# A change to a kernel

A Trainium2 kernel in raw Bass. Each change is traced through the code before it is run; then its result is given, and at the end why.

## The inputs

From the reference program:

~~~python
D_MODEL = 1024
BATCH = 1
SEQ = 512
DEPTH = 2
N_MIXERS = 4
HEAD_DIM = 64
ROPE_THETA = 500000.0
ROT_DIM = HEAD_DIM // 4
Q_BLOCK = 128
A_HEADS = 16
A_KV_HEADS = 4
A_WINDOW = 128
B_HEADS = 16
B_Q_RANK = 384
B_KV_RANK = 256
B_NOPE = 64
B_ROPE = 32
B_V = 64
C_HEADS = 16
C_KV_HEADS = 4
C_CMP_LEN = 32
C_CMP_STRIDE = 16
C_CMP_HIDDEN = 128
C_SEL_LEN = 64
C_N_SEL = 16
C_WINDOW = 512
D_HEADS = 8
D_SUB = 64
M_GROUPS = 4
M_PER_GROUP = 8
M_EXPERTS = M_GROUPS * M_PER_GROUP
M_TOPK = 2
M_HIDDEN = 512
LN_EPS = 1e-5
RMS_EPS = 1e-6
CTX_LEN = 256
GRID_W = 64
EPS = 1e-6
NEG_INF = -1e30
GLA_HEADS = 6
GLA_DK = 32
GLA_DV = 64
GLA_LOWRANK = 16
GLA_TAU = 16.0
GLA_CHUNK = 16
ROPE_BASE = 10000.0
SC_WIDTH = 256
SC_GROUPS = 4
NA_HEADS = 6
NA_DH = 64
NA_WIN_ROWS = 8
NA_WIN_COLS = 16
FFN_DIM = 2816
GLA_QK = GLA_HEADS * GLA_DK
GLA_V = GLA_HEADS * GLA_DV
NA_W = NA_HEADS * NA_DH
MIX_WIDTH = GLA_V + SC_WIDTH + NA_W
_drawn_inputs = setup_inputs
def setup_inputs(seed=0):
    out = dict(first_inputs(seed))
    for name, value in second_inputs(seed + 1).items():
        if name != "x":
            out[name + "_2"] = value
    return out
def setup_inputs(seed=0):
    import zlib
    import numpy as np
    out = dict(_drawn_inputs(seed))
    spreads = {}
    factors = {'a_sinks': 6.532,
     'b_q_norm': 8.0,
     'b_kv_norm': 7.293,
     'gla_wg2_fw_2': 2.717,
     'gla_bg_fw_2': 8.0,
     'gla_wg2_bw_2': 2.858,
     'gla_bg_bw_2': 8.0,
     'gla_norm_g_2': 6.408,
     'sc_conv_b_2': 8.0,
     'na_rpb_2': 64.0,
     'ffn_conv_b_2': 7.059,
     'norm_ffn_g_2': 2.954}
    for name, (base, spread) in spreads.items():
        noise = np.random.default_rng([zlib.crc32(name.encode()), seed]).standard_normal(out[name].shape)
        drawn = base * np.exp(spread * noise) if base else spread * noise
        out[name] = jnp.asarray(drawn.astype(out[name].dtype))
    for name, factor in factors.items():
        out[name] = (out[name] * factor).astype(out[name].dtype)
    return out
~~~

## The kernel

This version passes the check below. Parts that the changes do not touch are left out, as marked.

~~~python
import math
from contextlib import ExitStack
import numpy as np
import concourse.bass as bass
from concourse import mybir
F32 = mybir.dt.float32
F32R = mybir.dt.float32r
I32 = mybir.dt.int32
ALU = mybir.AluOpType
ACT = mybir.ActivationFunctionType
AX_X = mybir.AxisListType.X
P = 128
DM = 1024
KD = DM // P
T = 512
NT = T // P
# ... lines 17 to 19 left out
BANK = 512
NEG = -1e30
DEPTH = 2
ALPHA = (2 * DEPTH) ** 0.25
LN_EPS = 1e-5
# ... lines 25 to 51 left out
    parts = {}
# ... lines 53 to 80 left out
        inv = (1.0 / (f32(500000.0) ** (np.arange(rot // 2, dtype=f32) * f32(2.0 / rot)))).astype(f32)
        table(name, tok[:, :, None].astype(f32) * inv)
    nf = GLA_DK // 4
    inv = (f32(10000.0) ** (-np.arange(nf, dtype=f32) / nf)).astype(f32)
    row, c = (tok // GRID_W).astype(f32), (tok % GRID_W).astype(f32)
# ... lines 86 to 91 left out
class Order:
    def __init__(self, eng, sem):
        self.eng, self.sem, self.n = eng, sem, 0
    def done(self, ins):
        self.n += 1
        ins.then_inc(self.sem, 1)
        self.eng.wait_ge(self.sem, self.n)
class Program:
    def __init__(self, nc, ins, out):
        self.nc, self.ins, self.out = nc, ins, out
# ... lines 102 to 113 left out
    def sbuf(self, ctx, name, shape, dt=F32):
        self.uid += 1
        return ctx.enter_context(self.nc.sbuf_tensor(f"{name}_{self.uid}", shape, dt))
# ... lines 117 to 120 left out
        nc, sem = self.nc, self.Sems(self, name)
# ... lines 122 to 124 left out
            def _(sp):
                for dst, src in pairs[0::2]:
                    sp.dma_start(dst, src).then_inc(loaded_sp, 16)
                sp.wait_ge(loaded_sp, 16 * len(pairs[0::2]))
            @block.scalar
            def _(act):
                for dst, src in pairs[1::2]:
                    act.dma_start(dst, src).then_inc(loaded_act, 16)
                if len(pairs) > 1:
                    act.wait_ge(loaded_act, 16 * len(pairs[1::2]))
        self.end(sem)
    def transpose(self, name, groups, beside=None, loads=None):
        nc, sem = self.nc, self.Sems(self, name)
        turned, out_v, out_a, aside = sem("turned"), sem("out_v"), sem("out_a"), sem("aside")
# ... lines 139 to 146 left out
            def _(pe):
                for g, (srcs, dst, _, _) in enumerate(groups):
                    if g >= banks:
                        pe.wait_ge(out_a if g % 2 else out_v, (g - banks) // 2 + 1)
                    at = 0
                    for s in srcs:
                        n = s.shape[0]
                        ins = pe.transpose(psum_of(g)[:, at:at + n], s, ident[0:n, 0:n])
                        at += n
                    ins.then_inc(turned, 1)
            @block.vector
            def _(dve):
                for g in range(0, len(groups), 2):
                    srcs, dst, scale, bias = groups[g]
                    dve.wait_ge(turned, g + 1)
                    if scale is None:
                        dve.tensor_copy(dst, psum_of(g)).then_inc(out_v, 1)
                    elif bias is None:
                        dve.tensor_scalar(dst, psum_of(g), scale, None, ALU.mult).then_inc(out_v, 1)
                    else:
                        dve.tensor_scalar(dst, psum_of(g), scale, bias, ALU.mult, ALU.add).then_inc(out_v, 1)
            @block.scalar
            def _(act):
                for g in range(1, len(groups), 2):
                    srcs, dst, scale, bias = groups[g]
                    act.wait_ge(turned, g + 1)
                    if scale is None:
                        act.copy(dst, psum_of(g)).then_inc(out_a, 1)
                    elif bias is None:
                        act.activation(dst, psum_of(g), ACT.Copy, scale=scale).then_inc(out_a, 1)
                    else:
                        act.activation(dst, psum_of(g), ACT.Identity, bias=bias, scale=scale).then_inc(out_a, 1)
            if beside is not None:
                @block.gpsimd
                def _(pool):
                    beside(pool, aside)
            if loads is not None:
                @block.sync
                def _(sp):
                    loads(sp)
        self.end(sem)
    def split(self, name, parts):
        nc, sem = self.nc, self.Sems(self, name)
# ... lines 190 to 192 left out
            def _(act):
                for src, high, low in parts:
                    act.copy(high, src).then_inc(high_done, 1)
            @block.vector
            def _(dve):
                for n, (src, high, low) in enumerate(parts):
                    dve.wait_ge(high_done, n + 1)
                    dve.tensor_tensor(low, src, high.bitcast(F32), ALU.subtract)
        self.end(sem)
    def stream(self, name, X, K, blocks, convolution=None, ahead=None):
        nc, sem = self.nc, ahead["sem"] if ahead else self.Sems(self, name)
        R, S, banks = 4, 2, 8
        ntok = X.shape[2]
# ... lines 206 to 208 left out
        out_v, out_a, step, parted = sem("out_v"), sem("out_a"), sem("step"), sem("parted")
        taps_in, conv_step = sem("taps_in"), sem("conv_step")
        ctx = ExitStack()
        W = ahead["W"] if ahead else self.sbuf(ctx, "w_raw", [P, R, BANK])
        WS = [self.sbuf(ctx, n, [P, S, BANK], F32R) for n in ("w_high", "w_low")]
        XS = [self.sbuf(ctx, n, [P, S, ntok], F32R) for n in ("x_high", "x_low")]
# ... lines 215 to 220 left out
        turn = [sum(1 for h in range(g) if by_act[h] == by_act[g]) for g in range(len(jobs))]
# ... lines 222 to 251 left out
        with nc.Block() as block:
            @block.sync
            def _(sp):
                def tile(c, k, n, rest, turns):
                    src, w = blocks[c][0], blocks[c][1]
                    if ahead and c == 0 and isinstance(k, int) and k < peeled:
                        return
                    sp.wait_ge(low, n + 1)
                    sp.dma_start(W[:, rest, 0:w], src[:, bass.ds(k * w, w)]).then_inc(raw_in[rest], 16)
                def load_taps(c, k):
                    if c == 0 and k == K - 1 and convolution is not None:
                        sp.dma_start(convolution[1][:, :, :], convolution[2]).then_inc(taps_in, 16)
                tiles(sp, tile, load_taps)
# ... lines 265 to 368 left out
            def _(pe):
                def tile(c, k, n, rest, turns):
# ... lines 371 to 373 left out
                    def products(g, rest, stop):
                        by_weights = blocks[c][2]
                        _, (a, b), (x, y), _, _ = jobs[g]
                        for first, second in ((0, 0), (0, 1), (1, 0)):
                            st, mv = (WS[first], XS[second]) if by_weights else (XS[first], WS[second])
# ... lines 379 to 401 left out
    def weights_ahead(self, W, name):
        sem = self.Sems(self, name)
        return {"sem": sem, "W": W, "raw_in": [sem(f"raw_in{r}") for r in range(4)], "loaded": sem("loaded"), "loads": 0}
    def peeled(self, K):
        return K if K < 8 else (K % 4 or 4)
    def first_tiles(self, ahead, block, K, loads=()):
        def issue(sp):
            for k in range(min(4, self.peeled(K))):
                sp.dma_start(ahead["W"][:, k, 0:block[1]], block[0][:, k * block[1]:(k + 1) * block[1]]).then_inc(
                    ahead["raw_in"][k], 16)
            for dst, src in loads:
                sp.dma_start(dst, src).then_inc(ahead["loaded"], 16)
        return issue
    def first_weights(self, ahead, blocks):
        def issue(sp):
            units = [(b, k) for b in blocks for k in b[2]]
            for u, (b, k) in enumerate(units[0:4]):
# ... lines 419 to 425 stand in the diff
        w_high, w_low, used, turned, x_high, x_low, out_v, out_a, step, loaded, last_done = (sem(n) for n in (
            "w_high", "w_low", "used", "turned", "x_high", "x_low", "out_v", "out_a", "step", "loaded", "last_done"))
        ctx = ExitStack()
        K = len(sources)
        W = ahead["W"] if ahead else self.sbuf(ctx, "w_raw", [P, R, BANK])
        WS = [self.sbuf(ctx, n, [P, S, BANK], F32R) for n in ("w_high", "w_low")]
        tmp = self.sbuf(ctx, "gated", [P, BANK])
        given = not isinstance(sources, list)
        if given:
            XS = sources
            K = XS[0].shape[1]
        else:
            XS = [self.sbuf(ctx, n, [P, K, ntok], F32R) for n in ("x_high", "x_low")]
        ident = self.const("ident")
        units = [(c, i, k) for c, b in enumerate(blocks) for i, k in enumerate(b[2])]
        U, C = len(units), len(blocks)
# ... lines 442 to 445 left out
        turn = [sum(1 for h in range(g) if by_act[h] == by_act[g]) for g in range(len(jobs))]
# ... lines 447 to 468 left out
        def psum_of(g):
            return self.ps[:, g % 8, 0:blocks[jobs[g][0]][1]]
# ... lines 471 to 475 left out
            return [p for p in range(len(pieces)) if pieces[p][0] == k or pieces[p][0] in late]
# ... lines 477 to 483 stand in the diff
                    start["first"](sp)
                for u, (c, i, k) in enumerate(units):
                    if ahead and u < R:
                        if u == R - 1:
                            for dst, at in loads:
                                sp.dma_start(dst, at).then_inc(loaded, 16)
                        continue
                    if u >= R:
                        sp.wait_ge(w_low, u - R + 1)
# ... lines 493 to 496 left out
                    sp.dma_start(W[:, u % R, 0:w], src[:, at * w:(at + 1) * w]).then_inc(raw_in[u % R], 16)
                    if start:
                        start["between"](sp, u)
                    if u == min(R, U) - 1:
                        for dst, at in loads:
                            sp.dma_start(dst, at).then_inc(loaded, 16)
# ... lines 503 to 627 left out
        return (src, n, ks, [(t, out(t), leave(t)) for t in range(tiles)])
# ... lines 629 to 631 left out
        nc, sem = self.nc, self.Sems(self, name)
# ... lines 633 to 636 left out
        ctx = ExitStack()
# ... lines 638 to 645 left out
        S = [self.ps[:, 0:2, :].rearrange("p b n -> p (b n)"), self.ps[:, 2:4, :].rearrange("p b n -> p (b n)")]
# ... lines 647 to 756 left out
        nc, sem = self.nc, self.Sems(self, name)
        scored, masked, shifted, exps, sunk = (sem(n) for n in ("scored", "masked", "shifted", "exps", "sunk"))
        turned, out_v, out_a, mixed, left, step = (sem(n) for n in (
            "turned", "out_v", "out_a", "mixed", "left", "step"))
        aside = sem("aside")
# ... lines 762 to 769 left out
        turn = [sum(1 for v in range(u) if by_dve[v] == by_dve[u]) for u in range(U)]
        ctx = ExitStack()
# ... lines 772 to 779 left out
        S = lambda u: bank((u % SLOTS) * (2 if wide else 1), nk[u])
        TP = lambda u: bank(4 + u % TURNS, nk[u])
        O = lambda g: self.ps[:, 6 + g % 2, 0:len(groups[g][0]) * dv]
        of = lambda u, kind: stat[:, units[u][0] % 4, kind, units[u][1]:units[u][1] + 1]
        row = lambda g, kind: stat[:, g % 4, kind, 0:len(groups[g][0])]
# ... lines 785 to 906 left out
                def _(sp):
                    loads(sp)
            if beside is not None:
                @block.gpsimd
                def _(pool):
                    beside(pool, aside)
        ctx.close()
        self.end(sem)
    def norm(self, name, tiles, kind, eps, loads=(), issue=None):
        nc, sem = self.nc, self.Sems(self, name)
        stats, roots, scales, step, loaded = (sem(n) for n in ("stats", "roots", "scales", "step", "loaded"))
        normed, gained, biased = sem("normed"), sem("gained"), sem("biased")
        ctx = ExitStack()
# ... lines 920 to 922 left out
        mv = self.sbuf(ctx, "mv", [P, n, 4])
        inv = self.sbuf(ctx, "inv", [P, n, 2])
        eps_t = self.sbuf(ctx, "eps", [P, 1])
# ... lines 926 to 930 left out
                def _(sp):
                    for dst, src in loads:
                        sp.dma_start(dst, src).then_inc(loaded, 16)
                    if issue:
                        issue(sp)
# ... lines 936 to 970 left out
            def _(act):
                act.wait_ge(stats, 1)
                act.activation(mv[:, :, 3], mv[:, :, 2], ACT.Sqrt, bias=eps_t[:, :]).then_inc(roots, 1)
                act.wait_ge(scales, 1)
                for i, (src, dst, gain, bias) in enumerate(tiles):
                    if not by_act[i]:
                        continue
                    if kind == "rms":
                        act.activation(dst, src, ACT.Copy, scale=inv[:, i, 0:1]).then_inc(normed, 1)
                    else:
                        act.activation(dst, src, ACT.Identity, bias=inv[:, i, 1:2],
                                       scale=inv[:, i, 0:1]).then_inc(normed, 1)
            @block.gpsimd
            def _(pool):
                if biases:
                    pool.wait_ge(loaded, 16 * len(loads))
                    for i, (src, dst, gain, bias) in enumerate(tiles[:-1]):
                        pool.wait_ge(gained, i + 1)
                        pool.tensor_tensor(dst, dst, bias, ALU.add).then_inc(biased, 1)
                    pool.wait_ge(biased, n - 1)
# ... lines 991 to 993 left out
        nc, sem = self.nc, self.Sems(self, name)
        step = sem("step")
        with nc.Block() as block:
            @block.vector
            def _(dve):
                order = Order(dve, step)
                for x1, x2, cos, sin, t1, t2, t3 in jobs:
                    order.done(dve.tensor_tensor(t1, x2, sin, ALU.mult))
                    order.done(dve.tensor_tensor(t2, x1, sin, ALU.mult))
                    order.done(dve.tensor_tensor(t3, x1, cos, ALU.mult))
                    order.done(dve.tensor_tensor(x1, t3, t1, ALU.subtract))
                    order.done(dve.tensor_tensor(t3, x2, cos, ALU.mult))
                    order.done(dve.tensor_tensor(x2, t3, t2, ALU.add))
        self.end(sem)
    def norm_turn(self, name, tiles, kind, eps, loads=(), combine=None, finish=None, turn=None, beside=None, issue=None):
        nc, sem = self.nc, self.Sems(self, name)
        n = len(tiles)
        y_in = [sem(f"y_in{t}") for t in range(n)] if combine else []
        weighted, stats, roots, scales, normed, turned, step, loaded, prepared, out_v, out_a, highs, lows, aside = (
            sem(x) for x in ("weighted", "stats", "roots", "scales", "normed", "turned", "step", "loaded", "prepared",
                             "out_v", "out_a", "highs", "lows", "aside"))
        summed, centred, squared = (sem(x) for x in ("summed", "centred", "squared"))
        ctx = ExitStack()
        bn = self.sbuf(ctx, "bn", [P, n, 12])
        mv = self.sbuf(ctx, "mv", [P, n, 4])
        inv = self.sbuf(ctx, "inv", [P, n, 2])
        eps_t = self.sbuf(ctx, "eps", [P, 1])
# ... lines 1021 to 1038 left out
        with nc.Block() as block:
            if loads or combine:
                @block.sync
                def _(sp):
                    if combine:
                        for t in range(n):
                            sp.dma_start(YT[:, t], Y[t * 2 * P:(t + 1) * 2 * P].rearrange(
                                "(p r) d -> p r d", r=2)).then_inc(y_in[t], 16)
                    for dst, src in loads:
                        sp.dma_start(dst, src).then_inc(loaded, 16)
                    if issue:
                        issue(sp)
            @block.vector
            def _(dve):
                order = Order(dve, step)
                def statistics(t):
                    src = tiles[t][0]
                    if combine:
# ... lines 1057 to 1059 left out
                        order.done(dve.scalar_tensor_tensor(out=src, in0=YT[:, t, 1, :], scalar=weight[:, t, 1:2],
                                                            in1=src, op0=ALU.mult, op1=ALU.add,
                                                            accum_out=mv[:, t, 2:3]))
# ... lines 1063 to 1073 left out
                def scale(t):
# ... lines 1075 to 1080 left out
                    ins_.then_inc(scales, 1)
                def finish_rows(t):
                    if t == 0:
                        dve.wait_ge(loaded, 16 * len(loads))
                    dve.wait_ge(turned if turn else normed, t + 1)
                    order.done(dve.tensor_tensor(tiles[t][1], tiles[t][1], finish[0], ALU.mult))
                    order.done(dve.tensor_tensor(tiles[t][1], tiles[t][1], finish[1], ALU.add))
                def lower(i):
                    dve.wait_ge(highs, i + 1)
                    high = part_of(turn["XS"][0], i)
                    dve.tensor_tensor(part_of(turn["XS"][1], i), part_of(turn["XT"], i), high.bitcast(F32),
                                      ALU.subtract).then_inc(lows, 1)
                order.done(dve.memset(eps_t[:, :], eps))
                for t in range(n):
                    statistics(t)
                    if t >= 1:
                        scale(t - 1)
                    if t == 1 and turn and "prepare" in turn:
                        dve.wait_ge(loaded, 16 * len(loads))
# ... lines 1100 to 1106 stand in the diff
                    if by_dve[i]:
                        evac(dve, i)
                    if i >= 2 and "XS" in turn:
                        lower(i - 2)
                if turn and "XS" in turn:
                    lower(len(items) - 2)
                    lower(len(items) - 1)
                if finish:
                    for t in range(n - 1 if combine else 0, n):
                        finish_rows(t)
            @block.scalar
            def _(act):
                def weigh(t):
                    act.wait_ge(y_in[t], 16)
                    act.activation(YT[:, t, 0, :], YT[:, t, 0, :], ACT.Copy, scale=weight[:, t, 0:1]).then_inc(weighted, 1)
                def normalise(t):
                    src, dst = tiles[t]
                    act.wait_ge(scales, t + 1)
                    if kind == "rms":
                        act.activation(dst, src, ACT.Copy, scale=inv[:, t, 0:1]).then_inc(normed, 1)
                    else:
                        act.activation(dst, src, ACT.Identity, bias=inv[:, t, 1:2],
                                       scale=inv[:, t, 0:1]).then_inc(normed, 1)
# ... lines 1130 to 1134 left out
                for t in range(n):
                    if combine and t + 1 < n:
                        weigh(t + 1)
                    if combine:
                        act.wait_ge(centred, t + 1)
                        act.activation(YT[:, t, 0, :], tiles[t][0], ACT.Square, bias=mv[:, t, 0:1],
                                       accum_out=mv[:, t, 1:2]).then_inc(squared, 1)
# ... lines 1142 to 1144 left out
                    act.activation(mv[:, t, 3:4], mv[:, t, 1:2], ACT.Sqrt, bias=eps_t[:, :],
                                   scale=1.0 / DM if combine else 1.0).then_inc(roots, 1)
# ... lines 1147 to 1165 left out
            if turn:
                @block.tensor
                def _(pe):
                    for t in range(n):
                        part = [i for i, (a, b, _, _) in enumerate(turn["parts"]) if a <= t < b][0]
                        first = turn["parts"][part][0]
                        pe.wait_ge(normed, t + 1)
# ... lines 1173 to 1179 left out
                    if "logits" in turn:
                        w = turn["logits"][1]
                        m = w.shape[2]
                        pe.wait_ge(loaded, 16 * len(loads))
                        for k in range(KD):
                            pe.wait_ge(out_v if by_dve[k] else out_a, count[k])
                            for t in range(n):
                                ins_ = pe.matmul(self.ps[:, 0, t * m:(t + 1) * m], turn["XT"][:, k, t * P:(t + 1) * P],
# ... lines 1188 to 1190 left out
            if beside is not None:
                @block.gpsimd
                def _(pool):
# ... lines 1194 to 1203 stand in the diff
            if XT is not None:
                turn = {"XT": XT, "parts": [(0, NT, columns[:, 0, :], columns[:, 1, :])]}
                if XS is not None:
                    turn["XS"] = XS
            if logits is not None:
# ... lines 1209 to 1215 stand in the diff
            for a in range(0, tiles, 4):
                b = min(a + 4, tiles)
                groups.append(([X[:, t, k * P:(k + 1) * P] for t in range(a, b)],
                               XT[:, k, at + a * P:at + b * P],
                               None if scale is None else scale[:, k:k + 1],
                               None if bias is None else bias[:, k:k + 1]))
        self.transpose(name, groups, beside)
    def start_loads(self, sem, columns):
        ins, H = self.ins, self.H
# ... lines 1225 to 1227 left out
        def first(sp):
            sp.dma_start(self.consts[:, 0:P], ins["consts"][:, 0:P]).then_inc(ident_in, 16)
            piece(sp, 0)
        def piece(sp, q):
            c = slice(q * 2 * P, (q + 1) * 2 * P)
            sp.dma_start(H[:, :, c], tiled(ins["x"])[:, :, c]).then_inc(x_in[q], 16)
# ... lines 1234 to 1238 left out
            sp.dma_start(self.C[:, :, :], tiled(ins["ctx"])).then_inc(rest_in, 16)
# ... lines 1240 to 1243 left out
        def done(sp):
            sp.wait_ge(rest_in, 48)
        return {"first": first, "between": between, "rest": rest, "arrived": arrived, "done": done}
    def window_layer(self, columns):
        ins, H = self.ins, self.H
# ... lines 1249 to 1280 left out
        nc, sem = self.nc, self.Sems(self, "a_heads")
        roped, k_high, k_low, q_high, q_low, turned, out_v, out_a, step = (sem(n) for n in (
            "roped", "k_high", "k_low", "q_high", "q_low", "turned", "out_v", "out_a", "step"))
# ... lines 1284 to 1306 left out
                def _(pe):
                    for n in range(NT * PER_TILE):
                        t, g = n // PER_TILE, n % PER_TILE
                        if g == 0:
                            pe.wait_ge(k_low, 2 * t + 2)
                        if g == KG:
                            pe.wait_ge(q_low, t + 1)
                        if n >= 8:
                            pe.wait_ge(out_v if by_dve(n - 8) else out_a, outs(n - 8))
                        for i in range(per):
                            ins_ = pe.transpose(bank(n)[:, i * P:(i + 1) * P], source(t, g, i), ident)
                        ins_.then_inc(turned, 1)
# ... lines 1319 to 1388 left out
        return [("turn", [X[:, t, k * P:(k + 1) * P] for t in range(tiles)]) for k in range(KD)]
# ... lines 1390 to 1397 left out
        ex = {"sem": self.Sems(self, f"e{layer}")}
        ex["raw_in"] = [ex["sem"](f"raw_in{r}") for r in range(RAW)]
        for n in ("gathered", "high", "low", "listed"):
            ex[n] = ex["sem"](n)
# ... lines 1402 to 1414 left out
        src = self.ins[f"moe_{('gate', 'up', 'down')[m]}"]
# ... lines 1416 to 1427 left out
        nc, ins, H = self.nc, self.ins, self.H
# ... lines 1429 to 1459 left out
                def _(sp):
                    sp.dma_start(self.rows.rearrange("(t p) d -> p t d", p=P), H[:, :, :]).then_inc(rows_out, 16)
                    for v in range(RAW):
                        self.load_unit(sp, ex, layer, v, 0)
                    sp.wait_ge(rows_out, 16)
                @block.gpsimd
                def _(pool):
                    pool.wait_ge(rows_out, 16)
                    pool.wait_ge(cleared, 6)
                    pool.wait_ge(tokens_listed, 1)
                    pool.tensor_copy(ex["gidx"][:, :], cm["tokens"][:, 0:1]).then_inc(ex["listed"], 1)
                    pool.wait_ge(ex["listed"], 1)
                    self.gather(pool, ex)
# ... lines 1473 to 1508 left out
                    order.done(dve.tensor_tensor(cm["weight"][:, :, 0], gw[:, :], first[:, :], ALU.mult))
                    order.done(dve.tensor_tensor(cm["weight"][:, :, 1], cm["weight"][:, :, 0], e21[:, :], ALU.mult))
# ... lines 1511 to 1589 left out
        nc, ins = self.nc, self.ins
        Y = self.Y[layer]
# ... lines 1592 to 1595 left out
            sem, raw_in, gathered, listed = ex["sem"], ex["raw_in"], ex["gathered"], ex["listed"]
# ... lines 1597 to 1905 left out
    def latent_layer(self, parts):
        ins, H, nc = self.ins, self.H, self.nc
        with ExitStack() as outer:
            O = self.sbuf(outer, "o_rows", [P, NT, DM])
            W = self.sbuf(outer, "w_raw", [P, 4, BANK])
            with ExitStack() as ctx:
# ... lines 1912 to 1914 left out
                Q = self.sbuf(ctx, "q", [P, NT, B_HEADS * B_DQ])
                KR = self.sbuf(ctx, "k_rope", [P, NT, B_ROPE])
                with ExitStack() as c2:
                    C = O[:, :, :].rearrange("p t d -> p (t d)")[:, 0:NT * B_DOWN].rearrange("p (t d) -> p t d", t=NT)
                    split = B_QR
                    gq, gkv = self.sbuf(c2, "gq", [P, B_QR]), self.sbuf(c2, "gkv", [P, B_KVR])
                    with ExitStack() as c3:
                        XT = heads[:, 0:KD, :]
                        XS = [self.sbuf(c3, n, [P, KD, T], F32R) for n in ("x_high", "x_low")]
                        down = [self.token_block(src, n, NT, range(KD), lambda t, a=a, n=n: C[:, t, a:a + n],
                                                 lambda t: ("copy", None))
# ... lines 1926 to 1934 stand in the diff
                                           lambda t, c=c: Q[:, t, c * BANK:(c + 1) * BANK],
                                           lambda t: ("copy", B_DQ ** -0.5))
# ... lines 1937 to 1958 left out
                with ExitStack() as c2:
                    K = self.sbuf(c2, "k", [P, 2, B_HEADS, B_DQ])
# ... lines 1961 to 1979 left out
        nc, sem = self.nc, self.Sems(self, "b_heads")
        nope, rope_in, roped, turned, out_v, out_a, step = (sem(n) for n in (
            "nope", "rope_in", "roped", "turned", "out_v", "out_a", "step"))
# ... lines 1983 to 1994 left out
            def _(pool):
                for t in range(NT):
                    if t >= 2:
                        pool.wait_ge(turned, (t - 2) * PER_TILE + B_HEADS // per)
                    pool.tensor_copy(K[:, t % 2, :, B_NOPE:], KR[:, t, :].unsqueeze(1).broadcast_to(
                        [P, B_HEADS, B_ROPE])).then_inc(rope_in, 1)
                pool.wait_ge(rope_in, NT)
# ... lines 2002 to 2058 left out
        nc, sem = self.nc, self.Sems(self, name)
# ... lines 2060 to 2062 left out
            def _(dve):
                for dst, src in pairs[0::2]:
                    dve.tensor_copy(dst, src).then_inc(by_v, 1)
                dve.wait_ge(by_v, len(pairs[0::2]))
            @block.gpsimd
            def _(pool):
                for dst, src in pairs[1::2]:
                    pool.tensor_copy(dst, src).then_inc(by_p, 1)
                if len(pairs) > 1:
                    pool.wait_ge(by_p, len(pairs[1::2]))
        self.end(sem)
# ... lines 2074 to 2080 stand in the diff
        BT = self.sbuf(ctx, "b_adaT", [P, DEPTH, 6 * KD])
        WR = self.sbuf(ctx, "w_raw", [P, R, UNIT])
        def load(sp, n):
            sp.dma_start(WR[:, n % R, :], ins["w_ada"][n // 2][:, n % 2 * UNIT:(n % 2 + 1) * UNIT]).then_inc(
# ... lines 2085 to 2099 stand in the diff
            cleared, back_clear, selected, silu, c_high, c_low = (sem(n) for n in (
                "cleared", "back_clear", "selected", "silu", "c_high", "c_low"))
            high, low, used, rows_out = (sem(n) for n in ("high", "low", "used", "rows_out"))
            folded, added, turned, out = (sem(n) for n in ("folded", "added", "turned", "out"))
            parted = [sem(f"parted{q}") for q in range(2 * DEPTH)]
            back_in = [sem(f"back_in{layer}") for layer in range(DEPTH)]
            stored = sem("stored")
            CR, BT, WR = mod["CR"], mod["BT"], mod["WR"]
            CP = self.sbuf(ctx, "c_silu", [P, KD, 2])
            CS = self.sbuf(ctx, "c_split", [P, KD, P], F32R)
            select = self.sbuf(ctx, "select", [LOW_AT + 2, 2])
            WS = [self.sbuf(ctx, n, [P, S, UNIT], F32R) for n in ("w_high", "w_low")]
# ... lines 2112 to 2117 stand in the diff
            with nc.Block() as block:
                @block.sync
                def _(sp):
                    def part(q):
                        layer, piece = q // 2, q % 2
                        sp.wait_ge(rows_out, (q + 1) * (PER // 2))
                        for w, first in enumerate((0, LOW_AT)):
                            sp.dma_start(self.mod_parts[layer, w][:, piece * (NM // 2):(piece + 1) * (NM // 2)],
                                         rows[first:first + 2, q % 2, :]).then_inc(parted[q], 16)
                    def back_parts(layer, pieces):
# ... lines 2128 to 2130 left out
                        n = JK // 2 * pieces
                        for w in range(2):
# ... lines 2133 to 2139 stand in the diff
                            part(0)
                        if n == 2 * PER + PER // 2 + 4:
# ... lines 2142 to 2145 left out
                    for layer in range(DEPTH):
                        sp.wait_ge(out, layer + 1)
                        sp.dma_start(self.mod[layer].rearrange("v (j p) -> (v j) p", p=P), final[:, layer, :]).then_inc(
                            stored, 16)
                    sp.wait_ge(stored, 16 * DEPTH)
                @block.scalar
                def _(act):
                    def leave(c):
                        act.wait_ge(used, 2 * c + 2)
# ... lines 2155 to 2160 stand in the diff
                    act.wait_ge(cleared, 1)
                    act.copy(CS[:, :, 0:2], CP[:, :, :]).then_inc(c_high, 1)
                    for n in range(2 * BLOCKS):
                        act.wait_ge(raw_in[n % R], 16 * (n // R + 1))
# ... lines 2165 to 2170 stand in the diff
                    leave(BLOCKS - 1)
                @block.vector
                def _(dve):
                    def low_of(n):
                        dve.wait_ge(high, n + 1)
                        if n >= S:
                            dve.wait_ge(used, n - S + 1)
# ... lines 2178 to 2189 stand in the diff
                                      ALU.add).then_inc(selected, 1)
# ... lines 2191 to 2202 stand in the diff
                        pe.wait_ge(back_in[layer], 64)
                        for w in range(2):
# ... lines 2205 to 2245 left out
    def modulated(self, name, layer, which, XT, tiles, beside=None, XS=None, issue=None):
        nc, ins = self.nc, self.ins
# ... lines 2248 to 2266 left out
    def gate_rows(self, ctx, layer, part, vectors):
        G = self.sbuf(ctx, "gates", [P, vectors, DM])
        return G, [(G[:, v, :], self.mod[layer][v:v + 1, part * DM:(part + 1) * DM].broadcast_to([P, DM]))
                   for v in range(vectors)]
    def mixer_layer(self, layer):
        nc, ins = self.nc, self.ins
        last = layer == DEPTH - 1
        upd = NT if last else NTT
        with ExitStack() as outer:
            MX = self.sbuf(outer, "mixT", [P, KD, T + TC])
            UG = self.sbuf(outer, "u_gla", [P, NTT, 2 * QK + GV + 2 * GLA_LR])
            UR = self.sbuf(outer, "u_r", [P, upd, GV])
# ... lines 2279 to 2383 left out
        nc, ins = self.nc, self.ins
# ... lines 2385 to 2399 left out
                def _(sp):
                    sp.dma_start(W2[:, :], ins["gla_wg2"][layer]).then_inc(weights_in, 16)
                    loads(sp)
                    sp.wait_ge(weights_in, 16)
                @block.gpsimd
                def _(pool):
                    beside(pool, aside)
# ... lines 2407 to 2436 left out
                def _(act):
                    for g in (1, 3):
                        act.wait_ge(turned, g + 1)
                        lower_rank(act.copy, g).then_inc(low_a, 1)
                    for t in range(0, NTT, 2):
                        act.wait_ge(absolute, t + 2)
                        act.activation(G[:, t:t + 2, :], G[:, t:t + 2, :], ACT.Exp).then_inc(exps, 1)
                    for t in range(0, NTT, 2):
                        act.wait_ge(exps, t // 2 + 1)
                        act.activation(G[:, t:t + 2, :], G[:, t:t + 2, :], ACT.Ln, bias=1.0).then_inc(logs, 1)
# ... lines 2447 to 2494 left out
                def _(sp):
                    sp.dma_start(gain[:, :], self.ins["gla_norm_g"][layer:layer + 1, :].broadcast_to(
                        [P, GLA_DV])).then_inc(gain_in, 16)
                    sp.wait_ge(gain_in, 16)
                @block.gpsimd
                def _(pool):
                    pool.memset(QB[:, :, :, :, :], 0.0).then_inc(cleared, 1)
                    pool.wait_ge(cleared, 1)
# ... lines 2503 to 2610 left out
                sem(n) for n in ("updates", "up_out_v", "up_out_a", "zeroed", "blocked", "scanned", "scored", "masked",
                                 "mixed", "out_done", "turned", "rows_done"))
# ... lines 2613 to 2828 left out
        nc, ins = self.nc, self.ins
# ... lines 2830 to 2875 left out
                def _(sp):
                    sp.dma_start(CV[:, :, :, :], ins["ffn_conv"][layer]).then_inc(taps_in, 16)
                    def load(f):
                        sp.wait_ge(low, f + 1)
                        sp.dma_start(W[:, :], ins["ffn_w_up"][bass.ds(f + layer * NF, 1)].rearrange(
                            "e p n -> p (e n)")).then_inc(raw_in, 16)
                    with sp.Fori(0, NF // 2 - 1) as i:
                        for b in range(2):
                            load(i * 2 + (1 + b))
                    load(NF - 1)
                    sp.wait_ge(low, NF + 1)
                    following(sp)
# ... lines 2888 to 2958 left out
    def finish(self):
# ... lines 2960 to 2964 left out
    def build(self):
        nc = self.nc
        with ExitStack() as ctx:
            self.ps = ctx.enter_context(nc.psum_tensor("banks", [P, 8, BANK], F32))
            self.const_at, table = constant_columns()
            self.consts = ctx.enter_context(nc.sbuf_tensor("consts", [P, table.shape[1]], F32))
            self.H = ctx.enter_context(nc.sbuf_tensor("H", [P, NT, DM], F32))
            self.C = C = ctx.enter_context(nc.sbuf_tensor("C", [P, NTC, DM], F32))
            self.sinks = ctx.enter_context(nc.sbuf_tensor("sinks", [P, A_HEADS], F32))
            self.rows = nc.dram_tensor("token_rows", (T, DM), F32).ap()
            self.Y = [nc.dram_tensor(f"expert_rows{i}", (2 * T, DM), F32).ap() for i in range(DEPTH)]
            self.mod = [nc.dram_tensor(f"mod_rows{i}", (2, 6 * DM), F32).ap() for i in range(DEPTH)]
            self.mod_parts = nc.dram_tensor("mod_parts", (DEPTH, 2, 2, 6 * DM), F32).ap()
            self.MC = ctx.enter_context(nc.sbuf_tensor("MC", [P, DEPTH, 2 * 6 * KD], F32))
            self.window_layer(table.shape[1])
            with ExitStack() as c2:
                self.latent_layer(self.moe_layer(c2, 0))
# ... lines 2982 to 2989 stand in the diff
        for layer in range(DEPTH):
# ... lines 2991 to 3059 left out
~~~

## The check

Each version is built for the chip and then run in the instruction-level simulator with its race detector on. The run must end, and the outputs must be finite and agree with the reference within bounds. A version can fail by a data race, a semaphore race, a deadlock, NaN or inf, wrong values, a read of memory that it has not written, or a refusal by the build. The simulator fills memory that was never written with NaN and refuses most reads of bytes that still belong to an earlier tile.

## Change 1, to the kernel above

~~~diff
--- before.py
+++ after.py
@@ -419,7 +419,7 @@
                 at = k - min(b[2])
                 sp.dma_start(ahead["W"][:, u, 0:b[1]], b[0][:, at * b[1]:(at + 1) * b[1]]).then_inc(ahead["raw_in"][u], 16)
         return issue
-    def fused_stream(self, name, sources, ntok, blocks, loads=(), ahead=None, start=None):
+    def fused_stream(self, name, sources, ntok, blocks, loads=(), ahead=None, start=None, beside=None):
         R, S = 4, 4
         nc, sem = self.nc, ahead["sem"] if ahead else self.Sems(self, name)
         raw_in = ahead["raw_in"] if ahead else [sem(f"raw_in{r}") for r in range(R)]
@@ -477,7 +477,12 @@
         def leaves_after(u):
             return [g for c in range(C - 1) if u == min(begin[c + 1] - 1 + S, U - 1)
                     for g in range(first_job[c], first_job[c + 1])]
+        aside = sem("aside") if beside else None
         with nc.Block() as block:
+            if beside is not None:
+                @block.gpsimd
+                def _(pool):
+                    beside(pool, aside)
             @block.sync
             def _(sp):
                 if start:
@@ -1100,7 +1105,7 @@
                         turn["prepare"](dve, order)
                         dve.sem_inc(prepared, 1)
                 scale(n - 1)
-                if combine:
+                if combine and finish:
                     for t in range(n - 1):
                         finish_rows(t)
                 for i in range(len(items)):
@@ -1194,10 +1199,9 @@
                     beside(pool, aside)
         ctx.close()
         self.end(sem)
-    def layer_norm(self, name, i, j, XT=None, combine=None, XS=None, logits=None, issue=None):
+    def layer_norm(self, name, i, j, XT=None, combine=None, XS=None, logits=None, issue=None, rows=None):
         with ExitStack() as ctx:
-            g = self.sbuf(ctx, "gain", [P, DM])
-            b = self.sbuf(ctx, "bias", [P, DM])
+            g, b = rows or (self.sbuf(ctx, "gain", [P, DM]), self.sbuf(ctx, "bias", [P, DM]))
             columns = self.sbuf(ctx, "columns", [P, 2, KD])
             row = lambda a: a[i, j:j + 1, :].broadcast_to([P, DM])
             turn = None
@@ -1209,7 +1213,7 @@
                 turn["logits"] = logits
             self.norm_turn(name, [(self.H[:, t, :], self.H[:, t, :]) for t in range(NT)], "ln", LN_EPS,
                            ([] if logits is None else [logits[2]]) + [(columns[:, :, :], self.ins["ln_columns"][i, j]), (g[:, :], row(self.ins["ln_g"])),
-                            (b[:, :], row(self.ins["ln_b"]))], combine, (g[:, :], b[:, :]), turn, None, issue)
+                            (b[:, :], row(self.ins["ln_b"]))], combine, None if rows else (g[:, :], b[:, :]), turn, None, issue)
     def transpose_rows(self, name, X, tiles, XT, scale=None, bias=None, at=0, beside=None):
         groups = []
         for k in range(KD):
@@ -1926,9 +1930,15 @@
                                 for src, a, n in ((ins["b_w_down_q"], 0, split),
                                                   (ins["b_w_down_kv"], split, B_DOWN - split))]
                         down_ahead = self.weights_ahead(W, "b_down")
+                        rows = [Q[:, t, 0:DM] for t in range(2)]
+                        def finish_rows(pool, done):
+                            order = Order(pool, done)
+                            for t in range(NT):
+                                order.done(pool.tensor_tensor(H[:, t, :], H[:, t, :], rows[0][:, :], ALU.mult))
+                                order.done(pool.tensor_tensor(H[:, t, :], H[:, t, :], rows[1][:, :], ALU.add))
                         self.layer_norm("m0_ln", 0, 1, XT, parts + (KV[:, :, :].rearrange("p t (r d) -> p t r d", r=2),), XS,
-                                        None, self.first_weights(down_ahead, down))
-                        self.fused_stream("b_down", tuple(XS), T, down, (), down_ahead)
+                                        None, self.first_weights(down_ahead, down), rows)
+                        self.fused_stream("b_down", tuple(XS), T, down, (), down_ahead, None, finish_rows)
                     NC = (B_QR + B_KVR) // P
                     kq = B_QR // P
                     up = [self.token_block(ins["b_w_uq"][c], BANK, NT, range(kq),
@@ -2074,7 +2084,7 @@
     def modulation_buffers(self, ctx):
         ins = self.ins
         sem = self.Sems(self, "mod")
-        R, UNIT = 9, KD * BANK // 2
+        R, UNIT = 6, KD * BANK // 2
         raw_in = [sem(f"raw_in{u}") for u in range(R)]
         c_in, bias_in = sem("c_in"), sem("bias_in")
         CR = self.sbuf(ctx, "c_columns", [P, KD, 2])
@@ -2085,15 +2095,15 @@
                 raw_in[n % R], 16)
         def first(sp):
             sp.dma_start(CR[:, :, :], ins["c_columns"]).then_inc(c_in, 16)
-            sp.dma_start(BT[:, :, :], ins["b_adaT"]).then_inc(bias_in, 16)
             for n in range(R):
                 load(sp, n)
+            sp.dma_start(BT[:, :, :], ins["b_adaT"]).then_inc(bias_in, 16)
         return {"sem": sem, "R": R, "UNIT": UNIT, "raw_in": raw_in, "c_in": c_in, "bias_in": bias_in,
                 "CR": CR, "BT": BT, "WR": WR, "load": load, "first": first}
-    def modulation(self, mod):
+    def modulation(self, mod, parts):
         nc = self.nc
         NM, JK, LOW_AT = 6 * DM, 6 * KD, 32
-        BLOCKS, S, R, UNIT = DEPTH * NM // BANK, 4, mod["R"], mod["UNIT"]
+        BLOCKS, S, R, UNIT = DEPTH * NM // BANK, 3, mod["R"], mod["UNIT"]
         PER = BLOCKS // DEPTH
         with ExitStack() as ctx:
             sem, raw_in, c_in, bias_in = (mod[n] for n in ("sem", "raw_in", "c_in", "bias_in"))
@@ -2112,6 +2122,16 @@
             rows = self.sbuf(ctx, "mod_rows", [LOW_AT + 2, 2, NM // 2])
             back = self.sbuf(ctx, "mod_tiles", [2 * JK, DEPTH, 2, P])
             final = self.sbuf(ctx, "mod_final", [2 * JK, DEPTH, P])
+            Y, weight = parts
+            FIRST, STEP = 7, 3
+            y_in = [sem(f"y_in{t}") for t in range(NT)]
+            rows_in, weighted, centred, squared, roots, scales, normed, sums_step, rows_step = (sem(n) for n in (
+                "rows_in", "weighted", "centred", "squared", "roots", "scales", "normed", "sums_step", "rows_step"))
+            YT = self.sbuf(ctx, "y", [P, NT, 2, DM])
+            mv = self.sbuf(ctx, "mv", [P, NT, 4])
+            inv = self.sbuf(ctx, "inv", [P, NT, 2])
+            eps_t = self.sbuf(ctx, "eps", [P, 1])
+            gain, bias = (self.sbuf(ctx, n, [P, DM]) for n in ("gain", "bias"))
             ident = self.const("ident")
             sums = lambda layer: self.ps[:, 4 + layer, 0:2 * JK]
             at_row = lambda c: rows[:, c // (PER // 2) % 2, c % (PER // 2) * BANK:(c % (PER // 2) + 1) * BANK]
@@ -2133,7 +2153,15 @@
                             for v in range(2):
                                 sp.dma_start(back[v * JK:v * JK + n, layer, w, :], self.mod_parts[layer, w][
                                     v, 0:n * P].rearrange("(j p) -> j p", p=P)).then_inc(back_in[layer], 16)
+                    mod["first"](sp)
                     for n in range(R, 2 * BLOCKS):
+                        t, step = divmod(n - (FIRST - 1), STEP)
+                        if 0 <= t < NT and step == 0:
+                            sp.dma_start(YT[:, t], Y[t * 2 * P:(t + 1) * 2 * P].rearrange(
+                                "(p r) d -> p r d", r=2)).then_inc(y_in[t], 16)
+                        if n == FIRST + STEP:
+                            for dst, src in ((gain, self.ins["ln_g"]), (bias, self.ins["ln_b"])):
+                                sp.dma_start(dst[:, :], src[1, 1:2, :].broadcast_to([P, DM])).then_inc(rows_in, 16)
                         sp.wait_ge(low, n - R + 1)
                         mod["load"](sp, n)
                         if n == PER + PER // 2 + 4:
@@ -2155,6 +2183,22 @@
                         if c >= PER and c % (PER // 2) == 0:
                             act.wait_ge(parted[c // (PER // 2) - 2], 32)
                         act.copy(at_row(c)[0:LOW_AT + 2], self.ps[0:LOW_AT + 2, c % 4, :]).then_inc(rows_out, 1)
+                    def combine(t, step):
+                        if step == 0:
+                            act.wait_ge(y_in[t], 16)
+                            act.activation(YT[:, t, 0, :], YT[:, t, 0, :], ACT.Copy,
+                                           scale=weight[:, t, 0:1]).then_inc(weighted, 1)
+                        elif step == 1:
+                            act.wait_ge(centred, t + 1)
+                            act.activation(YT[:, t, 0, :], self.H[:, t, :], ACT.Square, bias=mv[:, t, 0:1],
+                                           accum_out=mv[:, t, 1:2]).then_inc(squared, 1)
+                            act.wait_ge(squared, t + 1)
+                            act.activation(mv[:, t, 3:4], mv[:, t, 1:2], ACT.Sqrt, bias=eps_t[:, :],
+                                           scale=1.0 / DM).then_inc(roots, 1)
+                        else:
+                            act.wait_ge(scales, t + 1)
+                            act.activation(self.H[:, t, :], self.H[:, t, :], ACT.Identity, bias=inv[:, t, 1:2],
+                                           scale=inv[:, t, 0:1]).then_inc(normed, 1)
                     act.wait_ge(c_in, 16)
                     act.activation(CP[:, :, :], CR[:, :, :], ACT.Silu).then_inc(silu, 1)
                     act.wait_ge(silu, 1)
@@ -2165,6 +2209,9 @@
                         if n >= S:
                             act.wait_ge(used, n - S + 1)
                         act.copy(WS[0][:, n % S, :], WR[:, n % R, :]).then_inc(high, 1)
+                        t, step = divmod(n - FIRST, STEP)
+                        if 0 <= t < NT:
+                            combine(t, step)
                         if n >= 4 and n % 2 == 0:
                             leave(n // 2 - 2)
                     leave(BLOCKS - 2)
@@ -2178,12 +2225,29 @@
                         dve.tensor_tensor(WS[1][:, n % S, :], WR[:, n % R, :], WS[0][:, n % S, :].bitcast(F32),
                                           ALU.subtract).then_inc(low, 1)
                     def finish(layer):
+                        dve.wait_ge(bias_in, 16)
                         dve.wait_ge(folded, layer + 1)
                         for v in range(2):
                             dve.tensor_tensor(self.MC[:, layer, v * JK:(v + 1) * JK], sums(layer)[:, v * JK:(v + 1) * JK],
                                               BT[:, layer, :], ALU.add).then_inc(added, 1)
                         dve.wait_ge(turned, layer + 1)
                         dve.tensor_copy(final[:, layer, :], self.ps[0:2 * JK, 6 + layer, 0:P]).then_inc(out, 1)
+                    order = Order(dve, sums_step)
+                    def combine(t, step):
+                        src = self.H[:, t, :]
+                        if step == 0:
+                            dve.wait_ge(weighted, t + 1)
+                            order.done(dve.scalar_tensor_tensor(out=src, in0=src, scalar=ALPHA, in1=YT[:, t, 0, :],
+                                                                op0=ALU.mult, op1=ALU.add))
+                            order.done(dve.scalar_tensor_tensor(out=src, in0=YT[:, t, 1, :], scalar=weight[:, t, 1:2],
+                                                                in1=src, op0=ALU.mult, op1=ALU.add,
+                                                                accum_out=mv[:, t, 2:3]))
+                            dve.tensor_scalar(mv[:, t, 0:1], mv[:, t, 2:3], -1.0 / DM, None, ALU.mult).then_inc(centred, 1)
+                        elif step == 1:
+                            dve.wait_ge(roots, t + 1)
+                            order.done(dve.reciprocal(inv[:, t, 0:1], mv[:, t, 3:4]))
+                            dve.scalar_tensor_tensor(out=inv[:, t, 1:2], in0=mv[:, t, 0:1], scalar=1.0,
+                                                     in1=inv[:, t, 0:1], op0=ALU.mult, op1=ALU.mult).then_inc(scales, 1)
                     dve.memset(CS[:, :, :].bitcast(F32), 0.0).then_inc(cleared, 1)
                     dve.memset(back[:, :, :, :], 0.0).then_inc(back_clear, 1)
                     dve.tensor_tensor(select[:, :], ident[0:LOW_AT + 2, 0:2], ident[0:LOW_AT + 2, LOW_AT:LOW_AT + 2],
@@ -2191,12 +2255,23 @@
                     dve.wait_ge(c_high, 1)
                     dve.tensor_tensor(CS[:, :, LOW_AT:LOW_AT + 2], CP[:, :, :], CS[:, :, 0:2].bitcast(F32),
                                       ALU.subtract).then_inc(c_low, 1)
-                    dve.wait_ge(bias_in, 16)
+                    order.done(dve.memset(eps_t[:, :], LN_EPS))
                     for n in range(2 * BLOCKS):
                         low_of(n)
+                        t, step = divmod(n - FIRST, STEP)
+                        if 0 <= t < NT:
+                            combine(t, step)
                         if n == 3 * PER + 4:
                             finish(0)
                     finish(1)
+                @block.gpsimd
+                def _(pool):
+                    order = Order(pool, rows_step)
+                    pool.wait_ge(rows_in, 32)
+                    for t in range(NT):
+                        pool.wait_ge(normed, t + 1)
+                        order.done(pool.tensor_tensor(self.H[:, t, :], self.H[:, t, :], gain[:, :], ALU.mult))
+                        order.done(pool.tensor_tensor(self.H[:, t, :], self.H[:, t, :], bias[:, :], ALU.add))
                 @block.tensor
                 def _(pe):
                     def fold(layer):
@@ -2982,8 +3057,7 @@
             with ExitStack() as c2:
                 parts = self.moe_layer(c2, 1)
                 mod = self.modulation_buffers(c2)
-                self.layer_norm("m1_ln", 1, 1, None, parts, None, None, mod["first"])
-                self.modulation(mod)
+                self.modulation(mod, parts)
             self.second_block()
             self.finish()
     def second_block(self):
~~~

### Trace

1. Hunks in order.
 - `fused_stream` gains `beside`, a semaphore `aside` and a Pool body.
 - `norm_turn` runs its early `finish_rows` only when `finish` is set.
 - `layer_norm` takes `rows` for gain and bias, and then passes `finish=None`.
 - `latent_layer` puts `rows` in `Q` and finishes H on Pool during b_down.
 - The modulation ring goes from R=9 to 6 and S from 4 to 3. `bias_in` moves later, and the m1 layer norm is woven into `modulation` on SP, ACT, DVE and Pool, with new YT, mv, inv, eps, gain and bias.
 - `build` drops the m1 `layer_norm` call.

2. Space in `modulation`. UNIT = 8*512/2 = 2048 fp32 = 8192 bytes. WR falls from 73728 to 49152 bytes, and the two WS from 65536 to 49152, so 40960 bytes are released. Added: YT 4*2*1024*4 = 32768, gain and bias 8192, mv 64, inv 32, eps 4, which is 41060. Net growth is 100 bytes before padding. The full total needs the width of `consts` and what `moe_layer` leaves in `c2`, which are left out; the growth is small.

3. Do gain and bias fit in `Q`? Its row is B_HEADS*B_DQ = 16*(64+32) = 1536, and `Q[:, t, 0:DM]` takes 1024 for t=0,1. They are SBUF fp32, legal for Pool. `Q` is filled by the up-projection blocks, whose outputs are `Q[:, t, c * BANK:...]`, after b_down. The b_down outputs go to `C`, a view of O, and YT is in KV. No overlap appears.

4. Which wait goes with the skipped `finish_rows`? Its t=0 call did `dve.wait_ge(loaded, 16 * len(loads))`, ahead of DVE's `evac`, which scales by `columns`. With `finish=None` and no "prepare", no DVE wait on `loaded` is printed in this path. However, the old non-combine form ran `range(n - 1 if combine else 0, n)` after the evacuations, so that general form cannot rely on this wait before `evac`. The body of `evac` (lines 1021 to 1038) and ACT's part (1147 to 1165) are left out. The printed lines show neither a missing wait nor the closing one; this stays a residual risk. Such a wait covers 48, hence also the two row DMAs that Pool reads in the next block.

5. Pool in b_down. H is normalised in place on ACT in m0_ln and read there by PE's transposes; the block ends before b_down. b_down is given `tuple(XS)`, so its matmuls do not read H. Each pair on Pool goes through `order.done`, which waits on `aside` after each instruction, so the add follows the multiply. The last wait is for 8.

6. SP order in `modulation`. BLOCKS = 2*6144/512 = 24, so 48 units. `first` issues CR, units 0 to 5, then BT. At n=6, t=0, step=0: YT[0] is issued before `wait_ge(low, 1)`. YT[1], [2], [3] go at n=9, 12, 15, and gain and bias at n=10. Each `y_in[t]` has one DMA and one wait for 16. `rows_in` gets two and is waited at the full 32, as the Trainium skill's DMA page demands for landed data.

7. Weave, t=0. ACT n=7 copies slot 7%3=1, raises `high` to 8, then waits `y_in[0]` and weights YT[0,0]. DVE n=7 makes low 8, waits `weighted` 1, forms the two sums into H with `order.done`, then `centred`. ACT n=8 raises `high` to 9 before waiting `centred` 1; Square and Sqrt follow, with `squared` between. DVE n=8 needs `high` 9, already given, then `roots` 1, reciprocal, `scales` 1. ACT n=9 raises `high` to 10, waits `scales` 1, and normalises. Every wait looks back to a step that precedes the other engine's block. Middle t=1 uses n=10 to 12 and the last t=3 uses 16 to 18, all below 48. No cycle.

8. Same-engine hazards. The Trainium skill's VectorE page warns that a DVE read straight after a write can be stale without a semaphore. The accumulator `mv[:, t, 2:3]` is read after `order.done`; `inv[:, t, 0:1]` likewise. `mv[:, t, 0:1]` is read again on DVE after `roots`, which ACT raises only after `centred`. YT[:, t, 1] is ordered by `weighted`, which follows ACT's `y_in`. ACT's Square overwrites YT[:, t, 0] after both sums finished. eps is written with `order.done` before any `centred`. On ACT, the in-place normalise comes after `squared` was awaited.

9. Pool in `modulation` waits `rows_in` 32, then `normed` t+1, so H[t] is complete. DVE does not touch H[t] again; its next combine is on H[t+1]. No PSUM operand is given to Pool.

10. Does the smaller ring deadlock? ACT's `leave(c)` at n=2c+4 needs `used` 2c+2 = n-2, which the copy of n (used >= n-3+1) already needs. At SP n=22, `part(0)` needs rows_out 6, that is leave(5) at ACT n=14, with unit 14 long loaded. ACT's c=12 at n=28 waits on `parted[0]`; SP reaches n=22 with only low 17. At n=34, low 29 is needed, which comes before leave(12) can block DVE. DVE's `finish(0)` is at n=40 after low 41; SP through n=46 needs only 41. The fold placement and lines 2142 to 2145 are left out.

11. Slot reuse: SP reloads WR[n%6] after low n-5, which implies both readers of unit n-6 are done. ACT and DVE both wait `used` n-S+1. `bias_in` is now waited at the head of `finish`, ahead of the printed BT reads.

12. Values: mv0 = -sum/1024, Square with that bias, Sqrt with scale 1/DM and eps, inv1 = mv0*inv0; the rows then take gain and bias of index 1,1, as the removed call asked. The dropped m1 `layer_norm` loses no work: its DMA `first` is now called in the block.

13. No fault is shown. The riskiest new access is Pool's in-place H update, closed by `pool.wait_ge(normed, t + 1)` with `order.done`. The unprinted `loaded` wait in m0_ln and the neutral space count leave some doubt. The forecast is a pass.

Verdict before the run: it passes the check (chance of passing: 80 in 100).

### Result

The version failed with a data race.

~~~text
RaceCondition: Single-core race (core 0)
READ(columns_218) without proper synchronization with prior op WRITE(columns_218) that updates m0_ln_loaded_229 to 16, but this READ only waited on m0_ln_loaded_229 >= 0 since its last clear or decrement (98 increments before that are not counted). The prior op is SDMA packets on HWDGE queue of SP (qSPDynamicHW) engines 0,1,2,3,4,5,6,7,8,9,10,11,12,13,14,15 (#255 on engine 0).
Prior Instruction I-4711 :  SP DMACopy out=[dt.float32@columns_218_set:[[16, 128], [1, 16]]] in=[dt.float32@in_ln_columns_dram_set+2048:[[16, 128], [1, 16]]] queue=qSPDynamicHW mode=Copy oob_is_err=True cce_op=AluOpType.bypass single_packet=False ant_dge_precooked=True  update:S[m0_ln_loaded_229]+=16
Current Instruction I-4763 : DVE TensorScalarPtr wait:S[m0_ln_turned_227]>=4 out=[dt.float32@qT_206_set:[[8192, 128], [1, 512]]] in=[dt.float32@banks_set:[[4096, 128], [1, 512]], dt.float32@columns_218_set:[[16, 128], [1, 1]], dt.float32@columns_218_set+8:[[16, 128], [1, 1]]] op0=AluOpType.mult reverse0=False op1=AluOpType.add reverse1=False apply_transpose=False is_tensor_scalar_addr=False is_scalar_tensor_tensor=False is_tensor_tensor_scan=False negate_second_output=False  update:S[m0_ln_out_v_231]++1
~~~

## Trying a fix

DVE's TensorScalarPtr, an evacuation of `m0_ln`, waits for `turned` 4 and reads two columns of `columns`. The DMA of `columns` raises `m0_ln_loaded` to 16, but DVE has waited for only 0 of it. Before the change, `if combine:` ran `finish_rows(0)`, whose `wait_ge(loaded, 16 * len(loads))` preceded `evac`. `layer_norm` now passes `finish=None`, and `if combine and finish:` drops that wait with the row work; step 4 saw this but left it open. `turned` orders PE, not SP's loads. DVE must wait for all three loads, 48, before its first evacuation, since a smaller count does not single out the first DMA. The branch that lost the wait is the place: the wait also puts the gain and bias loads before the block's end, ahead of Pool's reads in `b_down`.

~~~diff
--- before.py
+++ after.py
@@ -1109,4 +1109,6 @@
                     for t in range(n - 1):
                         finish_rows(t)
+                elif combine:
+                    dve.wait_ge(loaded, 16 * len(loads))
                 for i in range(len(items)):
                     if by_dve[i]:
~~~

DVE again waits for 48 before reading `columns`, and SP issues those three DMAs without waiting for DVE, so no cycle arises. No buffer or increment is added. ACT's left-out evacuations likely keep a wait of their own, since DVE's old wait did not order them. The remaining risk is a second fault in the code woven into `modulation`, which runs later; its printed waits trace cleanly, so a pass is likely. Chance of passing: 87 in 100.

The patched version passed the check.

The run confirms the cause and the patch cures the fault; the patched version was not run on a chip. It keeps the whole change, and gives up only the chance that DVE evacuates before the gain and bias rows land. That ACT keeps a wait of its own was a guess at left-out lines; the check reported no race there.

## Why change 1 failed

The rule comes from the message and agrees with the Trainium skill's DMA page: a read of data that SP loads must be ordered after a wait that shows the loading DMA complete, such as one for its semaphore, made by the reader or by an engine whose later signal the reader awaits, and of that semaphore only the full increment shows that the data has landed. A wait on the semaphore of an engine that has not learned of the load's completion, by its own wait or through another engine's signal, says nothing of it. Before the change these reads were protected only as a side effect of the row work that `finish_rows` did first.

On a chip the read is equally unordered and could return stale scale and bias; whether it would on a given run was not tried.

The trace in hindsight. Step 4 went wrong. It found the exact wait and the exact reader, then argued that because the non-combine form ran `range(n - 1 if combine else 0, n)` after the evacuations, the general form "cannot rely on this wait before `evac`". That only shows that the non-combine path needs some other protection. It says nothing of the combine path, where `for t in range(n - 1): finish_rows(t)` stood directly before the loop over `evac(dve, i)`. A further DVE wait was left open as a residual risk, with no printed line to support it, and the forecast of a pass then counted on it.

The printed code was enough to raise the alarm: every printed DVE wait on `loaded` in `norm_turn` sits in `finish_rows` or under `"prepare" in turn`. `m0_ln` now has `finish` as None, and the printed lines of `layer_norm` put no "prepare" in its `turn`; the late loop is likewise under `if finish:`.

Step 5 checked Pool's instructions only for their order against each other and for H, not for the arrival of the rows, which step 4 had rested on that unprinted wait. Step 13's "No fault is shown" followed from step 4. The counts in step 2, 41060 bytes against 40960 released, hold.

To carry over. When a change switches off a helper that also holds a semaphore wait, as `finish_rows` held the one on `loaded`, list the later reads that the wait ordered, on that engine or on others, and require a named replacement on the same path. A different path that manages without the wait proves nothing about this one.
